# A change to a kernel

A Trainium2 kernel in Tile. Each change is traced through the code before it is run; then its result is given, and at the end why.

## The inputs

From the reference program:

~~~python
D_MODEL = 1024
BATCH = 1
SEQ = 2048
DEPTH = 1
CHUNK = 64
MIX_WIDTH = D_MODEL
POOL_WIDTH = MIX_WIDTH // 2
POOL_WINDOWS = (2, 4, 8, 16)
POOL_GROUPS = len(POOL_WINDOWS)
POOL_GROUP_DIM = POOL_WIDTH // POOL_GROUPS
DN_WIDTH = MIX_WIDTH - POOL_WIDTH
DN_HEADS = 4
DN_HEAD_DIM = DN_WIDTH // DN_HEADS
CONV_K = 4
IN_COLS = POOL_WIDTH + 4 * DN_WIDTH + 2 * DN_HEADS
MEM_LEN = 256
XA_HEADS = 4
XA_HEAD_DIM = D_MODEL // XA_HEADS
D_FF = 4 * D_MODEL
EPS = 1e-6
kernel_name = "hymba_pool_gdn_memxattn_layer"
_drawn_inputs = setup_inputs
def setup_inputs(seed: int = 0) -> dict:
    key = jax.random.key(seed)
    ks = jax.random.split(key, 24)
    def nrm(k, shape, scale):
        return jax.random.normal(k, shape, jnp.float32) * scale
    def gain(k, shape):
        return 1.0 + 0.05 * jax.random.normal(k, shape, jnp.float32)
    L = DEPTH
    return {
        "x": nrm(ks[0], (BATCH, SEQ, D_MODEL), 1.0),
        "mem": nrm(ks[1], (BATCH, MEM_LEN, D_MODEL), 1.0),
        "norm_mix_g": gain(ks[2], (L, D_MODEL)),
        "w_in": nrm(ks[3], (L, D_MODEL, IN_COLS), D_MODEL ** -0.5),
        "w_pool": nrm(ks[4], (L, POOL_GROUPS, POOL_GROUP_DIM, POOL_GROUP_DIM), POOL_GROUP_DIM ** -0.5),
        "pool_scale": gain(ks[5], (L, POOL_WIDTH)),
        "conv_w": nrm(ks[6], (L, CONV_K, 3 * DN_WIDTH), CONV_K ** -0.5),
        "a_log": jnp.log(jax.random.uniform(ks[7], (L, DN_HEADS), jnp.float32, 1.0, 16.0)),
        "dt_bias": 0.5 + 0.1 * jax.random.normal(ks[8], (L, DN_HEADS), jnp.float32),
        "dn_out_norm_g": gain(ks[9], (L, DN_HEAD_DIM)),
        "w_out": nrm(ks[10], (L, MIX_WIDTH, D_MODEL), MIX_WIDTH ** -0.5),
        "norm_xattn_g": gain(ks[11], (L, D_MODEL)),
        "mem_norm_g": gain(ks[12], (L, D_MODEL)),
        "w_xq": nrm(ks[13], (L, D_MODEL, D_MODEL), D_MODEL ** -0.5),
        "w_xk": nrm(ks[14], (L, D_MODEL, D_MODEL), D_MODEL ** -0.5),
        "w_xv": nrm(ks[15], (L, D_MODEL, D_MODEL), D_MODEL ** -0.5),
        "w_xo": nrm(ks[16], (L, D_MODEL, D_MODEL), D_MODEL ** -0.5),
        "norm_mlp_g": gain(ks[17], (L, D_MODEL)),
        "w_up": nrm(ks[18], (L, D_MODEL, D_FF), D_MODEL ** -0.5),
        "w_down": nrm(ks[19], (L, D_FF, D_MODEL), D_FF ** -0.5),
        "final_norm_g": gain(ks[20], (D_MODEL,)),
    }
def setup_inputs(seed=0):
    import zlib
    import numpy as np
    out = dict(_drawn_inputs(seed))
    spreads = {}
    factors = {'dt_bias': 8.0,
     'dn_out_norm_g': 3.243,
     'norm_xattn_g': 8.0,
     'mem_norm_g': 8.0,
     'norm_mlp_g': 6.526}
    for name, (base, spread) in spreads.items():
        noise = np.random.default_rng([zlib.crc32(name.encode()), seed]).standard_normal(out[name].shape)
        drawn = base * np.exp(spread * noise) if base else spread * noise
        out[name] = __import__('jax').numpy.asarray(drawn.astype(out[name].dtype))
    for name, factor in factors.items():
        out[name] = (out[name] * factor).astype(out[name].dtype)
    return out
~~~

## The kernel

This version passes the check below. Parts that the changes do not touch are left out, as marked.

~~~python
from contextlib import ExitStack
import concourse.bass as bass
import concourse.tile as tile
from concourse import bass_utils, mybir
from concourse.masks import make_identity
from concourse._compat import with_exitstack
F32 = mybir.dt.float32
F32R = mybir.dt.float32r
BF16 = mybir.dt.bfloat16
AF = mybir.ActivationFunctionType
ALU = mybir.AluOpType
P = 128
S = 2048
D = 1024
DFF = 4096
MEM = 256
H = 4
TB = 512
NB = S // TB
NT = TB // P
KC = D // P
EPS = 1e-6
WINDOWS = (2, 4, 8, 16)
C_U, C_Q, C_K, C_V, C_Z = 0, 512, 1024, 1536, 2048
SW = 1056
G1, K1, K2, Q1, V1, HN, VO, TS, ND, PD = 2, 3, 2, 4, 5, 16, 4, 0, 3, 1
@with_exitstack
def hymba_layer(ctx: ExitStack, tc: tile.TileContext, x, mem, norm_mix_g, w_in, w_pool, pool_scale, conv_w,
                a_log, dt_bias, dn_out_norm_g, w_out, norm_xattn_g, mem_norm_g, w_xq, w_xk, w_xv, w_xo,
# ... lines 30 to 34 left out
    const = ctx.enter_context(tc.tile_pool(name="const", bufs=1))
    wp = ctx.enter_context(tc.tile_pool(name="wp", bufs=3))
    sm = ctx.enter_context(tc.tile_pool(name="sm", bufs=2))
    dram = ctx.enter_context(tc.tile_pool(name="dram", bufs=1, space=bass.MemoryType.DRAM))
    ps_acc = ctx.enter_context(tc.tile_pool(name="ps_acc", bufs=4, space=bass.MemoryType.PSUM))
    ps_tr = ctx.enter_context(tc.tile_pool(name="ps_tr", bufs=2, space=bass.MemoryType.PSUM))
    ps_dl = ctx.enter_context(tc.tile_pool(name="ps_dl", bufs=2, space=bass.MemoryType.PSUM))
    yT_d = [dram.tile([D, TB], F32, tag=f"yT_d{i}", name=f"yT_d{i}") for i in range(NB)]
    wop_d = dram.tile([TB, D], F32, tag="wop_d", name="wop_d")
    wqk_d = dram.tile([D, D], F32, tag="wqk_d", name="wqk_d")
    vwo_d = dram.tile([D, D], F32, tag="vwo_d", name="vwo_d")
    kTm_d = dram.tile([D, MEM], F32, tag="kTm_d", name="kTm_d")
    vTm_d = dram.tile([D, MEM], F32, tag="vTm_d", name="vTm_d")
    def acc_tile(nm):
        return ps_acc.tile([P, 512], F32, tag="acc", name=nm)
    def tr_tile(nm):
        return ps_tr.tile([P, 512], F32, tag="tr", name=nm)
    def dl_tile(nm):
        return ps_dl.tile([P, 512], F32, tag="dl", name=nm)
    ident = const.tile([P, P], F32, tag="ident", name="ident")
    make_identity(nc, ident)
    ones = const.tile([P, P], F32, tag="ones", name="ones")
    nc.vector.memset(ones, 1.0)
    mhalf = const.tile([P, 16], F32, tag="mhalf", name="mhalf")
    nc.vector.memset(mhalf, -0.5)
    def wsplit(src, a, n, nm):
        raw = wp.tile([P, SW], F32, tag="w32", name=f"ws_{nm}")[:, :a * n]
        nc.sync.dma_start(raw.rearrange("p (a n) -> p a n", a=a), src)
        hi = wp.tile([P, SW], F32R, tag="whi", name=f"wh_{nm}")[:, :a * n]
        lo = wp.tile([P, SW], F32R, tag="wlo", name=f"wl_{nm}")[:, :a * n]
        split_ps(hi, lo, raw)
        return hi.rearrange("p (a n) -> p a n", a=a), lo.rearrange("p (a n) -> p a n", a=a)
    def split_ps(hi, lo, ps, gain=None):
        if gain is None:
            nc.scalar.copy(hi, ps)
            nc.vector.tensor_tensor(lo, ps, hi.bitcast(F32), ALU.subtract)
        else:
            nc.scalar.activation(hi, ps, AF.Copy, scale=gain)
            nc.vector.scalar_tensor_tensor(lo, ps, gain, hi.bitcast(F32), ALU.mult, ALU.subtract)
    def mm3(ps, lh, ll, rh, rl, first, last):
        nc.tensor.matmul(ps, lhsT=lh, rhs=rh, start=first, stop=False)
        nc.tensor.matmul(ps, lhsT=lh, rhs=rl, start=False, stop=False)
        nc.tensor.matmul(ps, lhsT=ll, rhs=rh, start=False, stop=last)
    def powmh(dst, src, mul, add):
        n = dst.shape[-1]
        nc.gpsimd.tensor_scalar(dst, src, mul, add, ALU.mult, ALU.add)
        nc.gpsimd.tensor_tensor(dst, dst, mhalf[:, :n], ALU.pow)
    def rms_scale(dst, src, nm):
        ss = sm.tile([P, 1], F32, tag="ss", name=f"ss_{nm}", bufs=4)
        nc.scalar.activation(dst, src, AF.Square, accum_out=ss)
        rs = sm.tile([P, 1], F32, tag="rs", name=f"rs_{nm}", bufs=4)
        powmh(rs, ss, 1.0 / D, EPS)
        return rs
    w_in_v = w_in.rearrange("(k p) c -> p k c", p=P)
    hp = ctx.enter_context(tc.tile_pool(name="hp", bufs=8, side="right"))
    rctx = ctx.enter_context(ExitStack())
    xp = rctx.enter_context(tc.tile_pool(name="xp", bufs=4, side="right"))
    cvp = rctx.enter_context(tc.tile_pool(name="cvp", bufs=2, side="right"))
    with ExitStack() as actx:
        dp = actx.enter_context(tc.tile_pool(name="dp", bufs=1))
        d2 = actx.enter_context(tc.tile_pool(name="d2", bufs=2))
        def transposed_operand(src_tiles, ntok, gain, nm):
            res = []
            per = 512 // ntok
            for d0 in range(0, KC, per):
                hi = hp.tile([P, 512], F32R, tag="hhi", name=f"hhi_{nm}_{d0}")
                lo = hp.tile([P, 512], F32R, tag="hlo", name=f"hlo_{nm}_{d0}")
# ... lines 102 to 111 left out
        def step():
            for th in list(threads):
                try:
                    next(th)
                except StopIteration:
                    threads.remove(th)
        def dense(gen):
            for _ in gen:
                step()
        def hold(n):
            for _ in range(n):
                yield
        class Blk:
            pass
        def x_load(b):
            bk = Blk()
            bk.xts = []
            for t in range(NT):
                xt = xp.tile([P, D], F32, tag="xt", name=f"xt_{b}_{t}")
                nc.sync.dma_start(xt, x[b * TB + t * P:b * TB + (t + 1) * P, :])
                jk = d2.tile([P, D], BF16, tag="jk", name=f"jk_{b}_{t}", bufs=1)
                rs = rms_scale(jk, xt, f"x{b}_{t}")
                nc.vector.tensor_scalar_mul(xt, xt, rs)
                bk.xts.append(xt)
            return bk
        gst = const.tile([KC, P], F32, tag="gst", name="gst")
        nc.scalar.dma_start(gst, norm_mix_g.rearrange("o (k p) -> (o k) p", p=P))
        nxt_blk = x_load(0)
        gps = tr_tile("gps")
        nc.tensor.transpose(gps[:, :KC], gst, ident[:KC, :KC])
        g_mix = const.tile([P, KC], F32, tag="g_mix", name="g_mix")
        nc.vector.tensor_copy(g_mix, gps[:, :KC])
        ws0 = [wsplit(w_in_v[:, 4 * i:4 * i + 4, C_Z + 256:C_Z + 520], 4, 264, f"in0_{C_Z + 256}_{i}") for i in range(2)]
        inc4 = const.tile([P, H, P], F32, tag="inc4", name="inc4")
        nc.gpsimd.memset(inc4, 1.0)
        nc.gpsimd.affine_select(out=inc4, in_=inc4, pattern=[[0, H], [1, P]], base=0, channel_multiplier=-1,
                                compare_op=ALU.is_ge, fill=0.0)
        gt = const.tile([P, P], F32, tag="gt", name="gt")
        nc.gpsimd.memset(gt, 1.0)
        nc.gpsimd.affine_select(out=gt, in_=gt, pattern=[[-1, P]], base=-1, channel_multiplier=1,
                                compare_op=ALU.is_ge, fill=0.0)
        offm = const.tile([P, P], F32, tag="offm", name="offm")
        nc.vector.memset(offm, 1.0)
        for q4 in range(4):
            nc.vector.memset(offm[32 * q4:32 * q4 + 32, 32 * q4:32 * q4 + 32], 0.0)
        invc = const.tile([P, 16], F32, tag="invc", name="invc")
        for j in range(16):
            nc.vector.memset(invc[:, j:j + 1], 1.0 / (j + 1))
        Sst = dp.tile([P, H, P], F32, tag="Sst", name="Sst")
        Dm = dp.tile([P, 16, P], F32, tag="Dm", name="Dm")
        nc.gpsimd.memset(Dm, 0.0)
        halo = dp.tile([P, 12, 3], F32, tag="halo", name="halo")
        nc.vector.memset(halo, 0.0)
        uhalo = dp.tile([P, 4, 15], F32, tag="uhalo", name="uhalo")
        nc.vector.memset(uhalo, 0.0)
        VR = 77
        vec = const.tile([P, VR], F32, tag="vec", name="vec")
# ... lines 169 to 171 left out
        dtb = const.tile([P, H], F32, tag="dtb", name="dtb")
        nega = const.tile([P, H], F32, tag="nega", name="nega")
        def load_consts():
            vst = const.tile([VR, P], F32, tag="vst", name="vst")
            r0 = 0
            for src, n in ((norm_xattn_g, 8), (mem_norm_g, 8), (norm_mlp_g, 8), (pool_scale, 4), (dn_out_norm_g, 1)):
                nc.sync.dma_start(vst[r0:r0 + n, :], src.rearrange("o (k p) -> (o k) p", p=P))
                r0 += n
            nc.sync.dma_start(vst[r0:r0 + 48, :], conv_w.rearrange("j (c p) -> (j c) p", p=P))
            nc.sync.dma_start(dtb, dt_bias.partition_broadcast(P))
            nc.sync.dma_start(nega, a_log.partition_broadcast(P))
            vps = tr_tile("vps")
            nc.tensor.transpose(vps[:, :VR], vst, ident[:VR, :VR])
            nc.vector.tensor_copy(vec, vps[:, :VR])
            nc.scalar.activation(nega, nega, AF.Exp)
            nc.vector.tensor_scalar_mul(nega, nega, -1.0)
        def proj_tm(b, bk, c0, n, done):
            if b == 0 and n == 264:
                ws = ws0
            else:
                ws = [wsplit(w_in_v[:, 4 * i:4 * i + 4, c0:c0 + n], 4, n, f"in{b}_{c0}_{i}") for i in range(2)]
            for t in range(NT):
# ... lines 194 to 214 left out
        def gates(b, bk):
# ... lines 216 to 218 left out
            ab = sm.tile([P, NT, 8], F32, tag="ab", name=f"ab_{b}")
            nc.vector.scalar_tensor_tensor(ab, ba, -1.0, ba, ALU.mult, ALU.max)
            nc.scalar.activation(ab, ab, AF.Exp, scale=-1.0)
            mnb = sm.tile([P, NT, H], F32, tag="mnb", name=f"mnb_{b}")
            nc.vector.tensor_scalar_min(mnb, bb, 0.0)
            nc.scalar.activation(mnb, mnb, AF.Exp)
            den = sm.tile([P, NT, H], F32, tag="den", name=f"den_{b}")
            nc.vector.tensor_scalar_add(den, ab[:, :, 0:4], 1.0)
            nc.vector.reciprocal(den, den)
            beta = sm.tile([P, NT, H], F32, tag="beta", name=f"beta_{b}")
            nc.vector.tensor_tensor(beta, mnb, den, ALU.mult)
            nc.scalar.activation(ab, ab, AF.Ln, bias=1.0)
            gg = sm.tile([P, NT, H], F32, tag="gg", name=f"gg_{b}")
            nc.vector.scalar_tensor_tensor(gg, aa, 0.0, ab[:, :, 4:8], ALU.max, ALU.add)
            nc.vector.tensor_tensor(gg, gg, nega.unsqueeze(1).broadcast_to([P, NT, H]), ALU.mult)
            lnb = sm.tile([P, NT, H], F32, tag="lnb", name=f"lnb_{b}")
            nc.vector.scalar_tensor_tensor(lnb, bb, 0.0, ab[:, :, 0:4], ALU.min, ALU.subtract)
            bk.at = at = [dp.tile([P, H, P], F32, tag=f"at{t}", name=f"at{t}_{b}") for t in range(NT)]
            for t in range(NT):
                nc.gpsimd.tensor_tensor(at[t], inc4, gg[:, t, :].unsqueeze(2).broadcast_to([P, H, P]), ALU.mult)
            yield from hold(G1)
            pg = dl_tile(f"pg_{b}")
            ggf = gg.rearrange("p t h -> p (t h)")
            nc.tensor.matmul(pg[:, 0:16], lhsT=inc4[:, 0, :], rhs=ggf, start=True, stop=True)
            nc.tensor.matmul(pg[:, 16:32], lhsT=gt, rhs=ggf, start=True, stop=True)
            nc.tensor.matmul(pg[:, 32:48], lhsT=ones, rhs=ggf, start=True, stop=True)
            dec = sm.tile([P, 3, NT, H], F32, tag="dec", name=f"dec_{b}")
            nc.scalar.activation(dec.rearrange("p a t h -> p (a t h)"), pg[:, :48], AF.Exp)
            bk.gam, tail, bk.tot = dec[:, 0], dec[:, 1], dec[:, 2]
            bk.ngam = sm.tile([P, NT, H], F32, tag="ngam", name=f"ngam_{b}")
            nc.vector.tensor_scalar_mul(bk.ngam, bk.gam, -1.0)
            bk.kds = sm.tile([P, NT, H], F32, tag="kds", name=f"kds_{b}")
            nc.vector.tensor_tensor(bk.kds, tail, beta, ALU.mult)
            bk.gates = True
            for t in range(NT):
                pd = dl_tile(f"pd_{b}_{t}")
                nc.tensor.matmul(pd, lhsT=gt, rhs=at[t].rearrange("p h c -> p (h c)"), start=True, stop=True)
                for h in range(H):
                    nc.scalar.activation(at[t][:, h, :], pd[:, h * P:(h + 1) * P], AF.Exp, bias=lnb[:, t, h:h + 1])
                nc.gpsimd.tensor_tensor(at[t], at[t], inc4, ALU.mult)
                yield
            bk.decay = True
        def conv_silu(b, ps, ch, dst):
            raw = cvp.tile([P, 527], F32, tag="raw", name=f"raw_{b}_{ch}")
            nc.gpsimd.tensor_copy(raw[:, 0:3], halo[:, ch, :])
            nc.scalar.copy(raw[:, 3:515], ps)
            if b < NB - 1:
                nc.gpsimd.tensor_copy(halo[:, ch, :], raw[:, 512:515])
            ac = cvp.tile([P, 527], F32, tag="cac", name=f"cac_{b}_{ch}")
            a5 = ac[:, :512]
            nc.vector.tensor_scalar_mul(a5, raw[:, 0:512], g_cv[:, 0, ch:ch + 1])
            for j in range(1, 4):
                nc.vector.scalar_tensor_tensor(a5, raw[:, j:j + 512], g_cv[:, j, ch:ch + 1], a5, ALU.mult, ALU.add)
            nc.scalar.activation(dst, a5, AF.Silu)
        def tok_major(src, nm):
            pt = tr_tile(nm)
            for t in range(NT):
                nc.tensor.transpose(pt[:, t * P:(t + 1) * P], src[:, t * P:(t + 1) * P], ident)
            return pt
        def sumsq(pt, nm):
            ss = sm.tile([P, NT], F32, tag="sq4", name=f"sq4_{nm}", bufs=6)
            for t in range(NT):
                jk = d2.tile([P, P], BF16, tag="jq", name=f"jq_{nm}_{t}")
                nc.scalar.activation(jk, pt[:, t * P:(t + 1) * P], AF.Square, accum_out=ss[:, t:t + 1])
            return ss
        def k_head(b, bk, h, ps):
            sT = cvp.tile([P, 527], F32, tag="sT", name=f"sTk_{b}_{h}")
            conv_silu(b, ps, 4 + h, sT[:, :512])
            yield from hold(K1)
            pt = tok_major(sT, f"ptk_{b}_{h}")
            ss = sumsq(pt, f"k{b}_{h}")
            rk = sm.tile([P, NT], F32, tag="rk", name=f"rk_{b}_{h}", bufs=4)
            powmh(rk, ss, 1.0, EPS)
            kd = bk.kd
            nc.vector.tensor_tensor(kd[:, h], pt.rearrange("p (t c) -> p t c", t=NT),
                                    rk.unsqueeze(2).broadcast_to([P, NT, P]), ALU.mult)
            yield from hold(K2)
            pk = tr_tile(f"pkt_{b}_{h}")
            for t in range(NT):
                nc.tensor.transpose(pk[:, t * P:(t + 1) * P], kd[:, h, t, :], ident)
            nc.scalar.copy(bk.kT[:, h, :], pk)
            bk.nk += 1
            while not hasattr(bk, "gates"):
                yield
            nc.gpsimd.tensor_tensor(kd[:, h], kd[:, h], bk.kds[:, :, h:h + 1].broadcast_to([P, NT, P]), ALU.mult)
        def q_head(b, bk, h, ps):
            conv_silu(b, ps, h, bk.qT[:, h, :])
            yield from hold(Q1)
            pt = tok_major(bk.qT[:, h, :], f"ptq_{b}_{h}")
            ss = sumsq(pt, f"q{b}_{h}")
            nc.gpsimd.tensor_scalar(bk.sq[:, :, h], ss, float(P), float(P) * EPS, ALU.mult, ALU.add)
            bk.nq += 1
        def v_head(b, bk, h, ps):
            sT = cvp.tile([P, 527], F32, tag="sT", name=f"sTv_{b}_{h}")
            conv_silu(b, ps, 8 + h, sT[:, :512])
            yield from hold(V1)
            pt = tok_major(sT, f"ptv_{b}_{h}")
            nc.scalar.copy(bk.vv[:, h], pt.rearrange("p (t c) -> p t c", t=NT))
            bk.nv += 1
        def inverse(b, bk):
# ... lines 319 to 321 left out
            UT = bk.UT = dp.tile([P, 16, P], F32, tag="UT", name=f"UT_{b}")
# ... lines 323 to 329 left out
            ub = dp.tile([64, 32, 32], F32, tag="ub", name=f"ub_{b}")
            dU = dram.tile([4, 16, 32, 32], F32, tag="dU", name=f"dU_{b}", bufs=2)
# ... lines 332 to 335 left out
            xb = dp.tile([64, 32, 32], F32, tag="xb", name=f"xb_{b}")
            nc.gpsimd.memset(xb, 0.0)
            nc.gpsimd.memset(xb.rearrange("p r c -> p (r c)")[:, 0:1024:33], 1.0)
            tb = dp.tile([64, 256], F32, tag="tb", name=f"tb_{b}")
            with tc.high_priority():
                for i in range(31, 0, -1):
                    w = 32 - i
                    tv = tb[:, :i * w].rearrange("p (r c) -> p r c", r=i)
                    nc.vector.tensor_tensor(tv, ub[:, 0:i, i:i + 1].broadcast_to([64, i, w]),
                                            xb[:, i:i + 1, i:32].broadcast_to([64, i, w]), ALU.mult)
                    nc.vector.tensor_tensor(xb[:, 0:i, i:32], xb[:, 0:i, i:32], tv, ALU.subtract)
            dX = dram.tile([4, 16, 32, 32], F32, tag="dX", name=f"dX_{b}", bufs=2)
            nc.scalar.dma_start(dX.rearrange("q m r c -> (q m) r c"), xb)
            for q4 in range(4):
                sl = slice(32 * q4, 32 * q4 + 32)
                nc.scalar.dma_start(Dm[sl, :, sl], dX[q4].rearrange("m r c -> r m c"))
            yield from hold(HN)
            threads.append(horner(b, bk, (0, 2)))
            threads.append(horner(b, bk, (1, 3)))
        def horner(b, bk, ts):
            UT = bk.UT
            for t in ts:
                m4 = slice(4 * t, 4 * t + 4)
                pdt = tr_tile(f"pdt_{b}_{t}")
                for h in range(H):
                    nc.tensor.transpose(pdt[:, h * P:(h + 1) * P], Dm[:, 4 * t + h, :], ident)
                dT = d2.tile([P, H, P], F32, tag="gm", name=f"dT_{b}_{t}")
                nc.scalar.copy(dT, pdt.rearrange("p (h c) -> p h c", h=H))
                yield
                pv = dl_tile(f"pvt_{b}_{t}")
                for h in range(H):
                    nc.tensor.matmul(pv[:, h * P:(h + 1) * P], lhsT=UT[:, 4 * t + h, :], rhs=dT[:, h, :],
                                     start=True, stop=True)
                vT = d2.tile([P, H, P], F32, tag="vT", name=f"vT_{b}_{t}")
                nc.vector.tensor_tensor(vT, pv.rearrange("p (h c) -> p h c", h=H),
                                        offm.unsqueeze(1).broadcast_to([P, H, P]), ALU.mult)
                cur = Dm[:, m4, :]
                for it in range(3):
                    yield
                    px = dl_tile(f"px_{b}_{t}_{it}")
                    for h in range(H):
                        nc.tensor.matmul(px[:, h * P:(h + 1) * P], lhsT=vT[:, h, :], rhs=cur[:, h, :],
                                         start=True, stop=True)
                    if it < 2:
                        nx = d2.tile([P, H, P], F32, tag="hx", name=f"hx_{b}_{t}_{it}")
                    else:
                        nx = UT[:, m4, :]
                    nc.vector.tensor_tensor(nx, Dm[:, m4, :], px.rearrange("p (h c) -> p h c", h=H), ALU.subtract)
                    cur = nx
                bk.T.add(t)
                yield
        def qk(b, bk):
            while bk.nq < H or bk.nk < H or not hasattr(bk, "UT"):
                yield
            nc.gpsimd.tensor_tensor(bk.sq, bk.sq, mhalf.rearrange("p (t h) -> p t h", t=NT), ALU.pow)
            for t in range(NT):
                pq = dl_tile(f"pq_{b}_{t}")
                for h in range(H):
                    nc.tensor.matmul(pq[:, h * P:(h + 1) * P], lhsT=bk.kT[:, h, t * P:(t + 1) * P],
                                     rhs=bk.qT[:, h, t * P:(t + 1) * P], start=True, stop=True)
                nc.vector.tensor_tensor(bk.at[t], pq.rearrange("p (h c) -> p h c", h=H), bk.at[t], ALU.mult)
                yield
            bk.qk = True
        def chain(b, bk):
# ... lines 400 to 402 left out
            for t in range(NT):
# ... lines 404 to 407 left out
                if not fst:
# ... lines 409 to 419 left out
                    oq = d2.tile([P, H, P], F32, tag="oq", name=f"oq_{b}_{t}", bufs=1)
# ... lines 421 to 427 left out
                wv = d2.tile([P, H, P], F32, tag="wv", name=f"wv_{b}_{t}")
# ... lines 429 to 446 left out
                if fst:
                    nc.vector.tensor_copy(ov, p4.rearrange("p (h c) -> p h c", h=H))
                else:
                    nc.vector.tensor_tensor(ov, p4.rearrange("p (h c) -> p h c", h=H), oq, ALU.add)
                threads.append(y_tile(b, bk, t))
                yield
        def y_tile(b, bk, t):
            vv, sq, zt = bk.vv, bk.sq, bk.zt
            ov = vv[:, :, t, :]
            ms = sm.tile([P, H], F32, tag="ms", name=f"ms_{b}_{t}", bufs=4)
            for h in range(H):
                jk = d2.tile([P, P], BF16, tag="jq", name=f"jo_{b}_{t}_{h}")
                nc.scalar.activation(jk, vv[:, h, t, :], AF.Square, accum_out=ms[:, h:h + 1])
            s2 = sm.tile([P, H], F32, tag="s2", name=f"s2_{b}_{t}", bufs=4)
            nc.gpsimd.tensor_tensor(s2, sq[:, t, :], sq[:, t, :], ALU.mult)
            nc.gpsimd.tensor_tensor(s2, s2, ms, ALU.mult)
            powmh(s2, s2, 1.0 / P, EPS)
            nc.gpsimd.tensor_tensor(s2, s2, sq[:, t, :], ALU.mult)
            while bk.nz < NT:
                yield
            nc.gpsimd.tensor_tensor(zt[t], zt[t], s2.unsqueeze(2).broadcast_to([P, H, P]), ALU.mult)
            nc.vector.tensor_tensor(zt[t], zt[t], ov, ALU.mult)
            yield
            yield
            py = tr_tile(f"py_{b}_{t}")
            for h in range(H):
                nc.tensor.transpose(py[:, h * P:(h + 1) * P], zt[t][:, h, :], ident)
            yst = d2.tile([P, H, P], F32, tag="wv", name=f"yst_{b}_{t}")
            nc.scalar.activation(yst, py.rearrange("p (h c) -> p h c", h=H), AF.Copy, scale=g_dn)
            nc.scalar.dma_start(yT_d[b][TB:D, t * P:(t + 1) * P].rearrange("(h p) s -> p h s", p=P), yst)
        def pool_group(b, g, ps):
            w = WINDOWS[g]
            raw = cvp.tile([P, 527], F32, tag="raw", name=f"rawu_{b}_{g}")
# ... lines 480 to 484 left out
            while sh < w:
                nxt = cvp.tile([P, 527], F32, tag="cac" if sh in (1, 4) else "sT", name=f"pl_{b}_{g}_{sh}")
                off += sh
                nc.gpsimd.tensor_tensor(nxt[:, off:527], cur[:, off:527], cur[:, off - sh:527 - sh], ALU.add)
                cur, sh = nxt, sh * 2
            po = cvp.tile([P, 527], F32, tag="cac", name=f"po_{b}_{g}")
            nc.vector.scalar_tensor_tensor(po[:, 0:512], cur[:, 15:527], 1.0 / w, raw[:, 15:527],
                                           ALU.mult, ALU.subtract)
            if b == 0:
                nc.vector.tensor_tensor(po[:, 0:w], cur[:, 15:15 + w], invc[:, 0:w], ALU.mult)
                nc.vector.tensor_tensor(po[:, 0:w], po[:, 0:w], raw[:, 15:15 + w], ALU.subtract)
            nc.gpsimd.dma_start(yT_d[b][g * P:(g + 1) * P, :], po[:, 0:512])
        hcnt = [0]
        def ht(nm):
            hcnt[0] ^= 1
            return hp.tile([P, 512], F32, tag="hhi" if hcnt[0] else "hlo", name=nm)
        def w_pool_out():
            for g in range(4):
                wpl = sm.tile([P, P], F32, tag="wpl", name=f"wpl_{g}")
                nc.sync.dma_start(wpl, w_pool[g])
                pwt = tr_tile(f"pwt_{g}")
                nc.tensor.transpose(pwt[:, :P], wpl, ident)
                wpT = sm.tile([P, P], F32, tag="wpT", name=f"wpT_{g}")
                nc.scalar.activation(wpT, pwt[:, :P], AF.Copy, scale=g_psc[:, g:g + 1])
                for hf in range(2):
                    wo = ht(f"wo_{g}_{hf}")
                    nc.sync.dma_start(wo, w_out[g * P:(g + 1) * P, hf * 512:(hf + 1) * 512])
                    wn = ht(f"wn_{g}_{hf}")
                    pw = acc_tile(f"pw_{g}_{hf}")
                    nc.tensor.matmul(pw, lhsT=wpT, rhs=wo, start=True, stop=True)
                    nc.scalar.copy(wn, pw)
                    nc.scalar.dma_start(wop_d[g * P:(g + 1) * P, hf * 512:(hf + 1) * 512], wn)
                yield
        def mem_proj(wsrc, dst, nm):
            mts = []
            for t in range(2):
                ss = sm.tile([P, 2], F32, tag="ss2", name=f"ss2_{nm}_{t}")
                halves = []
                for i in range(2):
                    mt = ht(f"mt_{nm}_{t}_{i}")
                    nc.sync.dma_start(mt, mem[t * P:(t + 1) * P, i * 512:(i + 1) * 512])
                    jk = d2.tile([P, 512], BF16, tag="jk", name=f"jkm_{nm}_{t}_{i}", bufs=1)
                    nc.scalar.activation(jk, mt, AF.Square, accum_out=ss[:, i:i + 1])
                    halves.append(mt)
                rs = sm.tile([P, 1], F32, tag="rs", name=f"rsm_{nm}_{t}", bufs=4)
                nc.gpsimd.tensor_tensor(rs, ss[:, 0:1], ss[:, 1:2], ALU.add)
                powmh(rs, rs, 1.0 / D, EPS)
                for mt in halves:
                    nc.vector.tensor_scalar_mul(mt, mt, rs)
                mts.append(halves)
            yield
            mT = []
            for d0 in range(0, KC, 2):
                hi = hp.tile([P, 512], F32R, tag="hhi", name=f"mhi_{nm}_{d0}")
                lo = hp.tile([P, 512], F32R, tag="hlo", name=f"mlo_{nm}_{d0}")
                for dd in range(2):
                    d = d0 + dd
                    pt = tr_tile(f"ptm_{nm}_{d}")
                    for t in range(2):
                        nc.tensor.transpose(pt[:, t * P:(t + 1) * P], mts[t][d // 4][:, d % 4 * P:(d % 4 + 1) * P],
                                            ident)
                    sl = slice(dd * MEM, (dd + 1) * MEM)
                    split_ps(hi[:, sl], lo[:, sl], pt[:, :MEM], g_mem[:, d:d + 1])
                    mT.append((hi[:, sl], lo[:, sl]))
# ... lines 549 to 563 left out
        def mem_load(src, nm):
            sv = src.rearrange("(k p) m -> p k m", p=P)
            res = []
            for i in range(4):
                raw = ht(f"{nm}st_{i}")
                nc.sync.dma_start(raw.rearrange("p (k m) -> p k m", k=2), sv[:, 2 * i:2 * i + 2, :])
                hi = hp.tile([P, 512], F32R, tag="hhi", name=f"{nm}hi_{i}")
                lo = hp.tile([P, 512], F32R, tag="hlo", name=f"{nm}lo_{i}")
                split_ps(hi, lo, raw)
                res += [(hi[:, c * MEM:(c + 1) * MEM], lo[:, c * MEM:(c + 1) * MEM]) for c in range(2)]
            return res
        def mem_qk():
# ... lines 576 to 578 left out
            def prep(h):
# ... lines 580 to 585 left out
                for e in range(2):
                    hi = wp.tile([P, SW], F32R, tag="whi", name=f"wqh_{h}_{e}")
                    lo = wp.tile([P, SW], F32R, tag="wlo", name=f"wql_{h}_{e}")
# ... lines 589 to 629 left out
        for b in range(NB):
# ... lines 631 to 636 left out
            bk.zt = [dp.tile([P, H, P], F32, tag=f"zt{t}", name=f"zt{t}_{b}") for t in range(NT)]
            bk.ba = sm.tile([P, NT, 8], F32, tag="ba", name=f"ba_{b}")
            def z2_done(t, ps, bk=bk):
                nc.scalar.activation(bk.zt[t][:, 2:4, :], ps[:, 0:256].rearrange("p (h c) -> p h c", c=P), AF.Silu)
                nc.vector.tensor_copy(bk.ba[:, t, :], ps[:, 256:264])
            def z1_done(t, ps, bk=bk):
                nc.scalar.activation(bk.zt[t][:, 0:2, :], ps[:, 0:256].rearrange("p (h c) -> p h c", c=P), AF.Silu)
                bk.nz += 1
            dense(proj_tm(b, bk, C_Z + 256, 264, z2_done))
            threads.append(gates(b, bk))
            bk.kT = dp.tile([P, H, TB], F32, tag="kT", name=f"kT_{b}")
            bk.kd = dp.tile([P, H, NT, P], F32, tag="kd", name=f"kd_{b}")
            dense(proj_cm(b, bk, C_K, lambda h, ps: threads.append(k_head(b, bk, h, ps))))
            threads.append(inverse(b, bk))
            bk.qT = dp.tile([P, H, TB], F32, tag="qT", name=f"qT_{b}")
            bk.sq = sm.tile([P, NT, H], F32, tag="sq", name=f"sq_{b}")
            dense(proj_cm(b, bk, C_Q, lambda h, ps: threads.append(q_head(b, bk, h, ps))))
            threads.append(qk(b, bk))
            bk.vv = dp.tile([P, H, NT, P], F32, tag="vv", name=f"vv_{b}")
# ... lines 656 to 668 left out
            else:
# ... lines 670 to 672 left out
                opp = rctx.enter_context(tc.tile_pool(name="opp", bufs=8, side="right", reuse_waits="tile"))
        def op_tile(b, nm):
            pool = opp if b % 2 == 0 else hp
            return (pool.tile([P, TB], F32R, tag="hhi", name=f"{nm}h"),
                    pool.tile([P, TB], F32R, tag="hlo", name=f"{nm}l"))
# ... lines 678 to 680 left out
                def part(t, k2, wh, wl):
                    for kk in range(2):
                        k = k2 + kk
                        oh, ol = op[k]
                        mm3(pss[t], oh[:, t * P:(t + 1) * P], ol[:, t * P:(t + 1) * P], wh[:, kk, :], wl[:, kk, :],
                            k == 0, k == nk - 1)
# ... lines 687 to 697 left out
        def row_pair(w):
            v = w.rearrange("(k p) c -> p k c", p=P)
            return lambda k2, hf: v[:, k2:k2 + 2, hf * 512:(hf + 1) * 512]
        def norm_T(b, gain, key):
            hs, nm = st[b]["h"], f"{key}{b}"
            ts = []
            for t in range(NT):
                hn_ = bp["tp"].tile([P, D], F32, tag="hn", name=f"hn{nm}_{t}", bufs=4)
# ... lines 706 to 724 left out
        def stage_out(b):
            ops = []
            for k2 in range(0, KC, 2):
                for i in range(2):
                    if b == 0:
                        raw = ht(f"ys_{b}_{k2 + i}")
                    else:
                        raw = bp["apl"].tile([P, TB], F32, tag="hi", name=f"ys_{b}_{k2 + i}")
                    (nc.gpsimd if b == 0 else nc.sync).dma_start(raw, yT_d[b][(k2 + i) * P:(k2 + i + 1) * P, :])
                    hi, lo = op_tile(b, f"y{b}_{k2 + i}")
                    split_ps(hi, lo, raw)
                    ops.append((hi, lo))
                yield
            def load_h():
                if "h" not in st[b]:
                    hs = [bp["hpl"].tile([P, D], F32, tag="h", name=f"h{b}_{t}") for t in range(NT)]
                    parts = ((nc.scalar, 0, 512), (nc.gpsimd, 512, D)) if b == 0 else ((nc.gpsimd, 0, D),)
                    for eng, c0, c1 in parts:
                        for t in range(NT):
                            eng.dma_start(hs[t][:, c0:c1], x[b * TB + t * P:b * TB + (t + 1) * P, c0:c1])
                    st[b]["h"] = hs
                return st[b]["h"]
            if "hpl" in bp:
                load_h()
            def evac(t, hf, ps):
                hs = load_h()
                sl = slice(hf * 512, (hf + 1) * 512)
                nc.vector.tensor_tensor(hs[t][:, sl], ps, hs[t][:, sl], ALU.add)
            yield from gemm_tm(ops, lambda k2, hf: wop_v(k2, hf) if k2 < 4 else wor_v(k2, hf), KC, evac, f"o{b}")
        def stage_sc(b):
            prs = st[b]["pr"] = [[None] * NT for _ in range(2)]
            whole = [None] * NT
            def evac(t, hf, ps):
                psv = ps.rearrange("p (h m) -> p h m", h=2)
                if b < 2:
                    pr = bp["apl"].tile([P, TB], F32, tag="lo" if b else "hi", name=f"pr{b}_{t}_{hf}")
                else:
                    if hf == 0:
                        whole[t] = bp["tp"].tile([P, D], F32, tag="hn", name=f"pr{b}_{t}", bufs=4)
# ... lines 764 to 766 left out
                mx = sm.tile([P, 2], F32, tag="mx", name=f"mx{b}_{t}_{hf}", bufs=4)
                nc.vector.tensor_reduce(mx, psv, mybir.AxisListType.X, ALU.max)
                nc.vector.tensor_scalar_mul(mx, mx, -0.0625)
                sx = sm.tile([P, 2], F32, tag="sx", name=f"sx{b}_{t}_{hf}", bufs=4)
# ... lines 771 to 791 left out
        def stage_pv(b):
            hs = st[b]["h"]
            def evac(t, hf, ps):
                sl = slice(hf * 512, (hf + 1) * 512)
                nc.vector.tensor_tensor(hs[t][:, sl], ps, hs[t][:, sl], ALU.add)
            yield from gemm_tm(st[b]["pT"], vwo_r, KC, evac, f"v{b}")
        def stage_mlp(b, qt):
            n3, hs = st[b]["m"], st[b]["h"]
            aT = []
            for f2 in range(qt * 8, qt * 8 + 8, 2):
                ws = [wsplit(wup_v[:, 4 * i:4 * i + 4, f2 * P:(f2 + 2) * P], 4, 256, f"up{b}_{f2}_{i}") for i in range(2)]
                for ff in range(2):
# ... lines 804 to 808 left out
                    r_ = bp["tp"].tile([P, TB], F32, tag="r", name=f"r{b}_{f2}_{ff}")
                    nc.scalar.activation(r_, ps, AF.Relu)
                    nc.vector.tensor_tensor(r_, r_, r_, ALU.mult)
                    hi = bp["apl"].tile([P, TB], F32R, tag="hi", name=f"ah{b}_{f2}_{ff}")
                    lo = bp["apl"].tile([P, TB], F32R, tag="lo", name=f"al{b}_{f2}_{ff}")
# ... lines 814 to 816 left out
            def evac(t, hf, ps):
                sl = slice(hf * 512, (hf + 1) * 512)
                nc.vector.tensor_tensor(hs[t][:, sl], ps, hs[t][:, sl], ALU.add)
            half = [None] * NT
            def finish(t):
                ss, o_ = half[t]
                rows = out[b * TB + t * P:b * TB + (t + 1) * P, :]
                nc.scalar.activation(o_[:, :512], o_[:, :512], AF.Copy, scale=ss)
                nc.sync.dma_start(rows[:, :512], o_[:, :512])
                nc.vector.scalar_tensor_tensor(o_[:, 512:], hs[t][:, 512:], ss, gfin[:, 512:], ALU.mult, ALU.mult)
                nc.sync.dma_start(rows[:, 512:], o_[:, 512:])
            def fin_evac(t, hf, ps):
                evac(t, hf, ps)
                sl = slice(hf * 512, (hf + 1) * 512)
                if hf == 0:
                    o_ = bp["tp"].tile([P, D], F32, tag="hn", name=f"of{b}_{t}", bufs=4)
                    s0 = sm.tile([P, 1], F32, tag="fs", name=f"fs{b}_{t}", bufs=4)
                    nc.scalar.activation(o_[:, 512:], hs[t][:, sl], AF.Square, accum_out=s0)
                    nc.gpsimd.tensor_scalar(s0, s0, 1.0 / D, EPS, ALU.mult, ALU.add)
                    nc.vector.tensor_tensor(o_[:, sl], hs[t][:, sl], gfin[:, sl], ALU.mult)
                    half[t] = (s0, o_)
                    return
                s0, o_ = half[t]
                ss = sm.tile([P, 1], F32, tag="ss", name=f"fr{b}_{t}", bufs=4)
                nc.scalar.activation(o_[:, sl], hs[t][:, sl], AF.Square, accum_out=ss)
                nc.gpsimd.tensor_scalar(ss, ss, 1.0 / D, s0, ALU.mult, ALU.add)
                nc.gpsimd.tensor_tensor(ss, ss, mhalf[:, :1], ALU.pow)
                half[t] = (ss, o_)
                if t > 0:
                    finish(t - 1)
                if t == NT - 1:
                    finish(t)
            yield from gemm_tm(aT, lambda k2, hf: wdn_r(qt * 8 + k2, hf), 8, fin_evac if qt == 3 else evac, f"d{b}_{qt}",
                               split_end=b == NB - 1 and qt == 3)
        first = stage_out(0)
        for n, _ in enumerate(mem_vo()):
            step()
            if n >= VO:
                next(first)
        for _ in range(4):
# ... lines 857 to 863 left out
    for nm, nb_ in (("hpl", 8), ("tp", 2), ("apl", 10), ("gfp", 1)):
        bp[nm] = ctx.enter_context(tc.tile_pool(name=nm, bufs=nb_, reuse_waits="tile"))
    def run(main, side=iter(())):
        for _ in main:
            next(side, None)
        for _ in side:
            pass
    gfin = bp["gfp"].tile([P, D], F32, tag="gfin", name="gfin")
# ... lines 872 to 891 left out
_INS = ['x', 'mem', 'norm_mix_g', 'w_in', 'w_pool', 'pool_scale', 'conv_w', 'a_log', 'dt_bias', 'dn_out_norm_g',
        'w_out', 'norm_xattn_g', 'mem_norm_g', 'w_xq', 'w_xk', 'w_xv', 'w_xo', 'norm_mlp_g', 'w_up', 'w_down',
        'final_norm_g']
_OUTS = [((1, S, D), 'float32')]
def kernel(**inputs):
# ... lines 897 to 903 left out
    for name in _INS:
        a = _np.ascontiguousarray(inputs[name])
        arrays[f"in_{name}_dram"] = a
        args.append(nc.dram_tensor(f"in_{name}_dram", a.shape, _mybir.dt.from_np(a.dtype), kind="ExternalInput").ap())
    for i, (shape, dtype) in enumerate(_OUTS):
        dt = _mybir.dt.from_np(_np.dtype(dtype))
        args.append(nc.dram_tensor(f"out_{i}_dram", shape, dt, kind="ExternalOutput").ap())
# ... lines 911 to 916 left out
~~~

## The check

Each version is built for the chip and then run in the instruction-level simulator with its race detector on. The run must end, and the outputs must be finite and agree with the reference within bounds. A version can fail by a data race, a semaphore race, a deadlock, NaN or inf, wrong values, a read of memory that it has not written, or a refusal by the build. The simulator fills memory that was never written with NaN and refuses most reads of bytes that still belong to an earlier tile. Tile gives a tile its slot at its first write; tiles of one tag take their slots in the order in which the code first writes them, while other ready work may be reordered; a deadlock over slots is found when the kernel is built.

## Change 1, to the kernel above

~~~diff
--- before.py
+++ after.py
@@ -23,7 +23,7 @@
 WINDOWS = (2, 4, 8, 16)
 C_U, C_Q, C_K, C_V, C_Z = 0, 512, 1024, 1536, 2048
 SW = 1056
-G1, K1, K2, Q1, V1, HN, VO, TS, ND, PD = 2, 3, 2, 4, 5, 16, 4, 0, 3, 1
+G1, K1, K2, Q1, V1, HN, VO, TS, ND, PD = 3, 3, 2, 4, 5, (16, 16, 16, 16), 4, 0, 3, 1
 @with_exitstack
 def hymba_layer(ctx: ExitStack, tc: tile.TileContext, x, mem, norm_mix_g, w_in, w_pool, pool_scale, conv_w,
                 a_log, dt_bias, dn_out_norm_g, w_out, norm_xattn_g, mem_norm_g, w_xq, w_xk, w_xv, w_xo,
@@ -75,15 +75,13 @@
         nc.tensor.matmul(ps, lhsT=lh, rhs=rh, start=first, stop=False)
         nc.tensor.matmul(ps, lhsT=lh, rhs=rl, start=False, stop=False)
         nc.tensor.matmul(ps, lhsT=ll, rhs=rh, start=False, stop=last)
-    def powmh(dst, src, mul, add):
-        n = dst.shape[-1]
-        nc.gpsimd.tensor_scalar(dst, src, mul, add, ALU.mult, ALU.add)
-        nc.gpsimd.tensor_tensor(dst, dst, mhalf[:, :n], ALU.pow)
+    def powmh(dst, src, add):
+        nc.gpsimd.tensor_scalar(dst, src, add, -0.5, ALU.add, ALU.pow)
     def rms_scale(dst, src, nm):
         ss = sm.tile([P, 1], F32, tag="ss", name=f"ss_{nm}", bufs=4)
-        nc.scalar.activation(dst, src, AF.Square, accum_out=ss)
+        nc.scalar.activation(dst, src, AF.Square, scale=1.0 / 32, accum_out=ss)
         rs = sm.tile([P, 1], F32, tag="rs", name=f"rs_{nm}", bufs=4)
-        powmh(rs, ss, 1.0 / D, EPS)
+        powmh(rs, ss, EPS)
         return rs
     w_in_v = w_in.rearrange("(k p) c -> p k c", p=P)
     hp = ctx.enter_context(tc.tile_pool(name="hp", bufs=8, side="right"))
@@ -134,7 +132,7 @@
                 nc.vector.tensor_scalar_mul(xt, xt, rs)
                 bk.xts.append(xt)
             return bk
-        gst = const.tile([KC, P], F32, tag="gst", name="gst")
+        gst = sm.tile([P, P], F32, tag="wpT", name="gst")[:KC, :]
         nc.scalar.dma_start(gst, norm_mix_g.rearrange("o (k p) -> (o k) p", p=P))
         nxt_blk = x_load(0)
         gps = tr_tile("gps")
@@ -150,6 +148,8 @@
         nc.gpsimd.memset(gt, 1.0)
         nc.gpsimd.affine_select(out=gt, in_=gt, pattern=[[-1, P]], base=-1, channel_multiplier=1,
                                 compare_op=ALU.is_ge, fill=0.0)
+        gtr = const.tile([P, P], F32R, tag="gtr", name="gtr")
+        nc.gpsimd.tensor_copy(gtr, gt)
         offm = const.tile([P, P], F32, tag="offm", name="offm")
         nc.vector.memset(offm, 1.0)
         for q4 in range(4):
@@ -159,7 +159,7 @@
             nc.vector.memset(invc[:, j:j + 1], 1.0 / (j + 1))
         Sst = dp.tile([P, H, P], F32, tag="Sst", name="Sst")
         Dm = dp.tile([P, 16, P], F32, tag="Dm", name="Dm")
-        nc.gpsimd.memset(Dm, 0.0)
+        nc.vector.memset(Dm, 0.0)
         halo = dp.tile([P, 12, 3], F32, tag="halo", name="halo")
         nc.vector.memset(halo, 0.0)
         uhalo = dp.tile([P, 4, 15], F32, tag="uhalo", name="uhalo")
@@ -172,7 +172,7 @@
         dtb = const.tile([P, H], F32, tag="dtb", name="dtb")
         nega = const.tile([P, H], F32, tag="nega", name="nega")
         def load_consts():
-            vst = const.tile([VR, P], F32, tag="vst", name="vst")
+            vst = sm.tile([P, P], F32, tag="wpl", name="vst")[:VR, :]
             r0 = 0
             for src, n in ((norm_xattn_g, 8), (mem_norm_g, 8), (norm_mlp_g, 8), (pool_scale, 4), (dn_out_norm_g, 1)):
                 nc.sync.dma_start(vst[r0:r0 + n, :], src.rearrange("o (k p) -> (o k) p", p=P))
@@ -234,8 +234,18 @@
             lnb = sm.tile([P, NT, H], F32, tag="lnb", name=f"lnb_{b}")
             nc.vector.scalar_tensor_tensor(lnb, bb, 0.0, ab[:, :, 0:4], ALU.min, ALU.subtract)
             bk.at = at = [dp.tile([P, H, P], F32, tag=f"at{t}", name=f"at{t}_{b}") for t in range(NT)]
-            for t in range(NT):
-                nc.gpsimd.tensor_tensor(at[t], inc4, gg[:, t, :].unsqueeze(2).broadcast_to([P, H, P]), ALU.mult)
+            gs = [sm.tile([P, NT, H], F32R, tag=f"gs{i}", name=f"gs{i}_{b}", bufs=1) for i in range(2)]
+            nc.scalar.copy(gs[0], gg)
+            nc.vector.tensor_tensor(gs[1], gg, gs[0].bitcast(F32), ALU.subtract)
+            def masked(t):
+                res = []
+                for i, tag in enumerate(("gm", "hx")):
+                    m_ = d2.tile([P, H, P], F32R, tag=tag, name=f"gm{i}_{b}_{t}")
+                    nc.gpsimd.tensor_tensor(m_, inc4, gs[i].bitcast(F32)[:, t, :].unsqueeze(2).broadcast_to([P, H, P]),
+                                            ALU.mult)
+                    res.append(m_)
+                return res
+            ms_ = [masked(0), masked(1)]
             yield from hold(G1)
             pg = dl_tile(f"pg_{b}")
             ggf = gg.rearrange("p t h -> p (t h)")
@@ -252,7 +262,10 @@
             bk.gates = True
             for t in range(NT):
                 pd = dl_tile(f"pd_{b}_{t}")
-                nc.tensor.matmul(pd, lhsT=gt, rhs=at[t].rearrange("p h c -> p (h c)"), start=True, stop=True)
+                for i in range(2):
+                    nc.tensor.matmul(pd, lhsT=gtr, rhs=ms_[t][i].rearrange("p h c -> p (h c)"), start=i == 0, stop=i == 1)
+                if t + 2 < NT:
+                    ms_.append(masked(t + 2))
                 for h in range(H):
                     nc.scalar.activation(at[t][:, h, :], pd[:, h * P:(h + 1) * P], AF.Exp, bias=lnb[:, t, h:h + 1])
                 nc.gpsimd.tensor_tensor(at[t], at[t], inc4, ALU.mult)
@@ -288,7 +301,7 @@
             pt = tok_major(sT, f"ptk_{b}_{h}")
             ss = sumsq(pt, f"k{b}_{h}")
             rk = sm.tile([P, NT], F32, tag="rk", name=f"rk_{b}_{h}", bufs=4)
-            powmh(rk, ss, 1.0, EPS)
+            powmh(rk, ss, EPS)
             kd = bk.kd
             nc.vector.tensor_tensor(kd[:, h], pt.rearrange("p (t c) -> p t c", t=NT),
                                     rk.unsqueeze(2).broadcast_to([P, NT, P]), ALU.mult)
@@ -349,7 +362,7 @@
             for q4 in range(4):
                 sl = slice(32 * q4, 32 * q4 + 32)
                 nc.scalar.dma_start(Dm[sl, :, sl], dX[q4].rearrange("m r c -> r m c"))
-            yield from hold(HN)
+            yield from hold(HN[b])
             threads.append(horner(b, bk, (0, 2)))
             threads.append(horner(b, bk, (1, 3)))
         def horner(b, bk, ts):
@@ -460,7 +473,8 @@
             s2 = sm.tile([P, H], F32, tag="s2", name=f"s2_{b}_{t}", bufs=4)
             nc.gpsimd.tensor_tensor(s2, sq[:, t, :], sq[:, t, :], ALU.mult)
             nc.gpsimd.tensor_tensor(s2, s2, ms, ALU.mult)
-            powmh(s2, s2, 1.0 / P, EPS)
+            nc.gpsimd.tensor_scalar(s2, s2, 1.0 / P, EPS, ALU.mult, ALU.add)
+            nc.gpsimd.tensor_tensor(s2, s2, mhalf[:, :H], ALU.pow)
             nc.gpsimd.tensor_tensor(s2, s2, sq[:, t, :], ALU.mult)
             while bk.nz < NT:
                 yield
@@ -524,11 +538,11 @@
                     mt = ht(f"mt_{nm}_{t}_{i}")
                     nc.sync.dma_start(mt, mem[t * P:(t + 1) * P, i * 512:(i + 1) * 512])
                     jk = d2.tile([P, 512], BF16, tag="jk", name=f"jkm_{nm}_{t}_{i}", bufs=1)
-                    nc.scalar.activation(jk, mt, AF.Square, accum_out=ss[:, i:i + 1])
+                    nc.scalar.activation(jk, mt, AF.Square, scale=1.0 / 32, accum_out=ss[:, i:i + 1])
                     halves.append(mt)
                 rs = sm.tile([P, 1], F32, tag="rs", name=f"rsm_{nm}_{t}", bufs=4)
                 nc.gpsimd.tensor_tensor(rs, ss[:, 0:1], ss[:, 1:2], ALU.add)
-                powmh(rs, rs, 1.0 / D, EPS)
+                powmh(rs, rs, EPS)
                 for mt in halves:
                     nc.vector.tensor_scalar_mul(mt, mt, rs)
                 mts.append(halves)
@@ -738,7 +752,7 @@
             def load_h():
                 if "h" not in st[b]:
                     hs = [bp["hpl"].tile([P, D], F32, tag="h", name=f"h{b}_{t}") for t in range(NT)]
-                    parts = ((nc.scalar, 0, 512), (nc.gpsimd, 512, D)) if b == 0 else ((nc.gpsimd, 0, D),)
+                    parts = ((nc.sync, 0, 512), (nc.gpsimd, 512, D)) if b == 0 else ((nc.gpsimd, 0, D),)
                     for eng, c0, c1 in parts:
                         for t in range(NT):
                             eng.dma_start(hs[t][:, c0:c1], x[b * TB + t * P:b * TB + (t + 1) * P, c0:c1])
@@ -831,16 +845,15 @@
                 if hf == 0:
                     o_ = bp["tp"].tile([P, D], F32, tag="hn", name=f"of{b}_{t}", bufs=4)
                     s0 = sm.tile([P, 1], F32, tag="fs", name=f"fs{b}_{t}", bufs=4)
-                    nc.scalar.activation(o_[:, 512:], hs[t][:, sl], AF.Square, accum_out=s0)
-                    nc.gpsimd.tensor_scalar(s0, s0, 1.0 / D, EPS, ALU.mult, ALU.add)
+                    nc.scalar.activation(o_[:, 512:], hs[t][:, sl], AF.Square, scale=1.0 / 32, accum_out=s0)
+                    nc.gpsimd.tensor_scalar_add(s0, s0, EPS)
                     nc.vector.tensor_tensor(o_[:, sl], hs[t][:, sl], gfin[:, sl], ALU.mult)
                     half[t] = (s0, o_)
                     return
                 s0, o_ = half[t]
                 ss = sm.tile([P, 1], F32, tag="ss", name=f"fr{b}_{t}", bufs=4)
-                nc.scalar.activation(o_[:, sl], hs[t][:, sl], AF.Square, accum_out=ss)
-                nc.gpsimd.tensor_scalar(ss, ss, 1.0 / D, s0, ALU.mult, ALU.add)
-                nc.gpsimd.tensor_tensor(ss, ss, mhalf[:, :1], ALU.pow)
+                nc.scalar.activation(o_[:, sl], hs[t][:, sl], AF.Square, scale=1.0 / 32, accum_out=ss)
+                nc.gpsimd.tensor_scalar(ss, ss, s0, -0.5, ALU.add, ALU.pow)
                 half[t] = (ss, o_)
                 if t > 0:
                     finish(t - 1)
~~~

### Trace

1. Hunks in order.
- Constants: G1 2→3; HN becomes a 4-tuple.
- `powmh(dst, src, add)`: one gpsimd `tensor_scalar` with add, then pow by -0.5. `rms_scale`: Square with scale 1/32.
- `gst`: from const to `sm` tag "wpT", rows :8.
- `gtr`: new const [128,128] F32R, 512 B, gpsimd copy of `gt`.
- `Dm` memset: gpsimd to vector.
- `vst`: from const to `sm` tag "wpl", rows :77.
- gates: `gs0`, `gs1` (F32R [128,4,4], bufs=1), `masked(t)` in d2 tags "gm" and "hx"; two F32R matmuls into `pd`; `at[t]` first written by Exp.
- `k_head`: new powmh. `hold(HN[b])`. `y_tile`: explicit pair of instructions. `mem_proj`: scale 1/32. `load_h`: scalar queue to sync. `fin_evac`: scale 1/32, fused add and pow.

2. Arithmetic of the norms. (x/32)² = x²/1024, and D = 1024, so the accumulated sum is the mean; adding EPS and raising to -0.5 equals the old result. In `mem_proj` two half sums are added, each already over 1024: right. In `fin_evac`, s0 = half mean + EPS, then ss = (half mean + s0)^-0.5: same value. `k_head` formerly used mul 1.0, now dropped: same. In `y_tile` dst is [P,4], `mhalf[:, :H]` is four columns; unchanged meaning. Is any caller left with four arguments? The printed callers are rms_scale, k_head, y_tile and mem_proj, all adapted; norm_T is partly left out, and it may go through `rms_scale(dst, src, nm)`, whose signature stays.

3. Is `tensor_scalar` with op1 pow legal on gpsimd? The old code ran ALU.pow there as `tensor_tensor`, and `tensor_scalar` there with an immediate pair, also with the pointer `s0` as second scalar. The new form places a pointer `s0` as first scalar with an immediate second; a scalar operand may be an immediate or a [P,1] operand. Pow as a `tensor_scalar` op is not treated by the Trainium skill for this engine. Operands are SBUF: ss, rk, rs, s0 come from `sm`, so the rule against PSUM on GpSimd is kept. The in-place `powmh(rs, rs, EPS)` is elementwise. No printed line refuses it.

4. `gst` in tag "wpT": `sm` has bufs=2, and the tag's other users are wpT_0..3, [P,P] F32. `gst` is written by DMA, read by the `gps` transpose over `gst` and `ident[:KC,:KC]`, shapes [8,128] and [8,8]. It is released after that read, long before `w_pool_out`. The sliced tile is the same kind of handle as `wsplit` uses with `[:, :a * n]`. Only rows 0..7 are written, and only they are read. `vst`: rows 8+8+8+4+1 = 29, plus 48 = 77 = VR, all written before the transpose of `vst`. Tag "wpl" has two slots; wpl_0 takes another or waits for a read that depends on nothing later. These close with `nc.tensor.transpose(vps[:, :VR], vst, ident[:VR, :VR])`.

5. Space. const loses gst 512 B and vst 512 B and gains gtr 512 B. `sm` gains gs0 and gs1, 64 B each (padding to at most 128 B): 256 B. Net about -256 B; d2's "gm" and "hx" keep [P,H,P] of 4-byte elements, 2048 B, at two bufs. No growth.

6. `gtr` operands. `nc.gpsimd.tensor_copy(gtr, gt)` writes F32R, so rounding takes place in a producer; gt is 0/1, exact. `masked` writes m_ as F32R by gpsimd from inc4 (0/1) times gs[i] read as F32. gs[0] is a ScalarE copy to F32R and gs[1] = gg - gs[0], written F32R, the same scheme as `split_ps`. The product of 0/1 and a rounded value is the rounded value, so hi + lo keeps gg's precision as mm3 does elsewhere. Mixed dtypes? lhsT F32R and rhs F32R agree. `gs[i].bitcast(F32)[:, t, :]` is [128,4], unsqueezed and broadcast to [128,4,128]: matches m_. Out is `pd`, 512 fp32 columns, one bank.

7. Accumulation flags: i=0 start=True stop=False; i=1 start=False stop=True. The first clears the bank's bits and overwrites, the second adds, which is how the Trainium skill's PSUM page orders a group. No other matmul enters that bank, since each dl tile is [P,512] F32, 2048 B.

8. Slots of "gm" and "hx", the main question. Both have two bufs. In gates: masked(0), masked(1) fill gm slots 0,1 and hx slots 0,1. At t=0: the pd matmuls read ms_[0], then masked(2) reuses gm slot 0, whose readers are already written. t=1: pd reads ms_[1], masked(3) takes slot 1. t=2, t=3 no new tile; ms_ then has 4 entries, so ms_[3] exists. Can another tile be first written between masked(1) and its reads? The users are horner's dT ("gm") and nx ("hx"). Between gates' creation and its t=0 there lies `hold(G1)`, three yields, so other threads may write in between.

9. Suppose horner(b-1) still runs while gates(b) holds masked(0), masked(1). horner dT would be first written after them in gm and need slot 0, thus waiting for pd_b_0's matmuls, written later. Is that a cycle? pd_b_0 is tensor work in program order behind horner's matmul on UT and dT, which was written earlier. PE would have pvt before pd in its queue, pvt waits for dT, dT waits for masked(0)'s release, which waits for pd: a deadlock if the order is kept. So does horner(b-1) overlap gates(b)?

10. horner(b-1) starts HN=16 yields after inverse(b-1), itself appended after the K projection. After that come the Q projection, V, and further stages (lines 656–668 left out), plus the next block's Z projection. Per block the dense calls visible are z2 (NT steps at least), K (4), Q (4), then V, z1 and pool in left-out lines. proj_tm has 4 tiles and proj_cm 4 channels; yields per item are unseen. If each item yields once, Q, V, z1 and pool give 4+4+4+4 = 16 steps after K, and then the next block's z2 and K add 8. inverse starts stepping at Q's first step, with unseen waits (lines 319–321, nk < H: k_head needs K1+K2 = 5 further yields after its PE step). So inverse would finish its hold some 21 steps after K, inside the next block. Horner then runs about five to six yields per t, two t's per thread: roughly 11 steps, beginning near step 21.

11. gates(b+1) is appended after z2 of block b+1, which under that count is step 20; its `masked` comes at its first step, 21 and pd_0 at step 24. Horner(b) begins about step 22 to 24 and would write dT for t=0 and t=1 in that window. This is overlap under the assumed count; proj yields and any drain loop in lines 631–636 or 656–668 are unseen. Yet the code before also supports carry-over: `at`, `UT`, `Dm` are single-buffered. at[t] of block b+1 was formerly first written in gates at the same point, while `qk(b)` and chain(b) read at[t] of block b. qk(b) is a thread waiting for UT and nq; chain(b) uses at after T contains t. Had horner(b), thus chain(b), still lain ahead in writing when gates(b+1) first wrote at, that earlier code would have had the same form of stall: at0_{b+1} written first in a bufs=1 tag, then old at0_b read by chain. The kernel passed with it.

12. That argument settles the point: `bk.at[t]` of block b is written by qk(b) and, being the masked q·k, must be read by chain(b), which follows `bk.T.add(t)` of horner(b). For at{t} with one slot, block b's last reader had to be traced before gates(b+1)'s first write to avoid waiting on a later instruction. So in the passing code all horner(b) work precedes gates(b+1)'s at writes in code order. The new masked calls sit at exactly that place, and the step order is otherwise unchanged except G1. chain's reads of at lie in left-out lines, so this rests on the only sensible use of qk's product.

13. Does horner(b) overlap gates(b) itself? inverse(b) is appended after K, then at least 16 steps; gates(b) is appended one projection earlier and ends in 3+4 steps, so its last pd is traced before horner(b). G1 by one later delays `bk.gates` and `bk.decay` one step; users such as `while not hasattr(bk, "gates")` wait by yielding.

14. Removed at pre-write: Exp reads pd with bias lnb and writes at[t][:, h, :] for all four h before the inc4 multiply; nothing reads at unwritten. gs with bufs=1: next block's write waits for masked(3)'s reads, written earlier. Dm's vector memset precedes all DMA writes. `load_h`'s sync DMA for columns 0:512 is a plain copy into hs; readers are tracked by Tile.

15. Forecast: the riskiest access is masked's early hold on "gm"/"hx" against horner; the one-slot `at{t}` tags already force horner(b) ahead of gates(b+1). Deadlock remains the chief residual, with pow in `tensor_scalar` next. A pass is expected.

Verdict before the run: it passes the check (chance of passing: 75 in 100).

### Result

The version was refused by the build.

~~~text
AssertionError: tensor_scalar on nc.gpsimd: op0=add and op1=pow must each be one of bypass, add, subtract, mult, max, min, is_equal, is_gt, is_ge, is_le, is_lt, the Pool engine's TENSOR_SCALAR op set (neuron-cc: NCC_IXCG966 "Instruction engine check failed (Pool)"; a bit-vector op pair is a Vector-engine-only form there, NCC_IBIR766). not_equal and the bit-vector ops run on nc.vector.tensor_scalar; divide, pow, mod and abs_max on neither engine's tensor_scalar
  line 137, in hymba_layer: nxt_blk = x_load(0)
  line 131, in x_load: rs = rms_scale(jk, xt, f"x{b}_{t}")
  line 84, in rms_scale: powmh(rs, ss, EPS)
  line 79, in powmh: nc.gpsimd.tensor_scalar(dst, src, add, -0.5, ALU.add, ALU.pow)
~~~

## Trying a fix

The build refuses `tensor_scalar` on `nc.gpsimd` with `op0=add` and `op1=pow`: the Pool engine's set for that instruction ends without pow, and the message adds that `nc.vector.tensor_scalar` has no pow either. The call path is `x_load(0)`, `rms_scale`, `powmh`, so the first norm of block 0 already stops the build. Change 1 set this off by folding the add and the power into one instruction. The kernel before it raised to the power with `tensor_tensor` against `mhalf`, which passed. `fin_evac` holds the same slip, `s0` added and then -0.5 as the power, and would be refused later. A repair must take pow out of both `tensor_scalar` calls. Mending `powmh` itself serves `rms_scale`, `k_head` and `mem_proj` together and keeps the 1/32 scaling.

~~~diff
--- before.py
+++ after.py
@@ -77,5 +77,7 @@
         nc.tensor.matmul(ps, lhsT=ll, rhs=rh, start=False, stop=last)
     def powmh(dst, src, add):
-        nc.gpsimd.tensor_scalar(dst, src, add, -0.5, ALU.add, ALU.pow)
+        n = dst.shape[-1]
+        nc.gpsimd.tensor_scalar(dst, src, 1.0, add, ALU.mult, ALU.add)
+        nc.gpsimd.tensor_tensor(dst, dst, mhalf[:, :n], ALU.pow)
     def rms_scale(dst, src, nm):
         ss = sm.tile([P, 1], F32, tag="ss", name=f"ss_{nm}", bufs=4)
@@ -854,5 +856,6 @@
                 ss = sm.tile([P, 1], F32, tag="ss", name=f"fr{b}_{t}", bufs=4)
                 nc.scalar.activation(o_[:, sl], hs[t][:, sl], AF.Square, scale=1.0 / 32, accum_out=ss)
-                nc.gpsimd.tensor_scalar(ss, ss, s0, -0.5, ALU.add, ALU.pow)
+                nc.gpsimd.tensor_tensor(ss, ss, s0, ALU.add)
+                nc.gpsimd.tensor_tensor(ss, ss, mhalf[:, :1], ALU.pow)
                 half[t] = (ss, o_)
                 if t > 0:
~~~

Both powers return to `tensor_tensor` with `mhalf`, whose 16 columns cover the widths 1 and 4, and the adds use forms that the passing kernel has. The values stay the mean plus EPS to the power -0.5, and no tile is added. The refusal came before `gates` was built, so a stall over the "gm" and "hx" slots or a fault in the `gtr` matmuls may have been hidden. These remain the main risk; a pass is expected. Chance of passing: 80 in 100.

The patched version passed the check.

The run confirms that the patch cures the refusal reported in `powmh` and, with the same pair of ops also taken out of `fin_evac`, that the rest of change 1 passes alongside it, though no hunk was tested alone; the patched version was not run on a chip. The try's phrase "the mean plus EPS" does not hold for `k_head`: its `ss` is the sum of squares without a 1/32 scale, so its value stays the sum plus EPS to the power -0.5, as before the change. It gives up the fused add and power in both places, and keeps the 1/32 scaling and the F32R masks. The slot stall that the forecast named did not appear. `powmh` could also add by `tensor_scalar_add`, as `fin_evac` does for `s0`.

## Why change 1 failed

The deciding rule comes from the message: on `nc.gpsimd`, each op of a `tensor_scalar` has to belong to that instruction's own listed set, whatever the engine accepts in another instruction. In its printed lines the kernel before the change used `tensor_scalar` there only for mult and add and took every power by `tensor_tensor`; that was what protected these lines.

On a chip. The build refuses this version, so no program exists and nothing reaches a chip.

The trace in hindsight. Step 3 raised the right question and closed it wrongly with "No printed line refuses it", taking the lack of a refusal as permission. `tensor_tensor` with pow and `tensor_scalar` with mult and add being legal apart does not make `tensor_scalar` with pow legal. The printed code hinted at it: every pow runs as `tensor_tensor` against `mhalf`, a tile kept only to hold -0.5, where an immediate would otherwise do. The `y_tile` hunk even keeps that form.

The message is not about space, and the patched version passed with the change's tiles in place, so nothing ran against step 5's conclusion that they fit.

Steps 9 to 12 infer thread order from an assumed step count and an inferred read of `at`. Step 12's "settles the point" is too strong: other ready work may be reordered, so the earlier pass does not prove that order of tracing. Nor do all the new calls sit at the old place of the `at` writes: `masked(2)` and `masked(3)` are written after `hold(G1)`, inside the `pd` loop. The patched version keeps `masked`, `G1` at 3 and `HN` at 16 for every block, so the deadlock feared there did not occur; the pass does not show that step 12's reason for it is right.

Step 15's "A pass is expected" follows from step 3's closure, and it ranked a deadlock above pow, which was the fault.

To carry over. When a change fuses two Pool instructions into one `tensor_scalar`, check each op against that instruction's own set on that engine; pow running there as `tensor_tensor` does not make it legal as a `tensor_scalar` op.
